# A change to a kernel

A Trainium2 kernel in Tile. Each change is traced through the code before it is run; then its result is given, and at the end why.

## The inputs

From the reference program:

~~~python
D_MODEL = 1024
BATCH = 1
SEQ = 512
DEPTH = 1
GRID_W = 64
N_MEM = 256
HEAD_DIM = 64
NA_HEADS = 6
NA_WIDTH = NA_HEADS * HEAD_DIM
NA_WIN_ROWS = 8
NA_WIN_COLS = 16
RW_HEADS = 6
RW_WIDTH = RW_HEADS * HEAD_DIM
DECAY_LORA = 64
AAA_LORA = 64
GATE_LORA = 128
MEM_HEADS = 4
MEM_WIDTH = MEM_HEADS * HEAD_DIM
N_BRANCH = 3
N_EXPERTS = 16
EC_CAPACITY = 2
EXPERT_FF = 2 * D_MODEL
RMS_EPS = 1e-6
GN_EPS = 64e-5
IN_WIDTHS = (NA_WIDTH, NA_WIDTH, NA_WIDTH, RW_WIDTH, RW_WIDTH, RW_WIDTH, DECAY_LORA, AAA_LORA, GATE_LORA, MEM_WIDTH, D_MODEL, D_MODEL, D_MODEL)
D_IN = sum(IN_WIDTHS)
CHUNK = 64
MIX_A_WIDTH = D_MODEL // 2
MIX_B_WIDTH = D_MODEL - MIX_A_WIDTH
A_GROUPS = 8
A_GROUP_DIM = MIX_A_WIDTH // A_GROUPS
A_BLOCK = 128
B_HEADS = 8
B_HEAD_DIM = MIX_B_WIDTH // B_HEADS
B_LEFT_CHUNKS = 8
B_BAND = (B_LEFT_CHUNKS + 1) * CHUNK
REL_CLIP = 128
PEER_HEADS = 8
PEER_NKEYS = 128
PEER_EXPERTS = PEER_NKEYS * PEER_NKEYS
PEER_QDIM = 256
PEER_HALF = PEER_QDIM // 2
EPS = 1e-6
def setup_inputs(seed=0):
    out = dict(first_inputs(seed))
    for name, value in second_inputs(seed + 1).items():
        if name != "x":
            out[name + "_2"] = value
    return out
def setup_inputs(seed=0):
    import zlib
    import numpy as np
    out = dict(_drawn_inputs(seed))
    spreads = {}
    factors = {'norm_mix_g': 3.11,
     'norm_mem_g': 8.0,
     'na_rpb': 5.493,
     'rw_mu_w': 7.635,
     'rw_w2': 2.843,
     'rw_a0': 3.193,
     'rw_k_k': 27.675,
     'rw_k_a': 4.714,
     'rw_ln_g': 23.326,
     'rw_ln_b': 18.137,
     'norm_ffn_g': 3.375,
     'ln_mix_g_2': 3.97,
     'gmlp_norm_g_2': 20.282,
     'q_norm_g_2': 8.0,
     'k_norm_g_2': 8.0,
     'rel_bias_2': 24.149,
     'ln_ffn_g_2': 64.0,
     'gmlp_b_s_2': 3.545}
    for name, (base, spread) in spreads.items():
        noise = np.random.default_rng([zlib.crc32(name.encode()), seed]).standard_normal(out[name].shape)
        drawn = base * np.exp(spread * noise) if base else spread * noise
        out[name] = jnp.asarray(drawn.astype(out[name].dtype))
    for name, factor in factors.items():
        out[name] = (out[name] * factor).astype(out[name].dtype)
    return out
~~~

## The kernel

This version passes the check below. Parts that the changes do not touch are left out, as marked.

~~~python
import numpy as np
import concourse.bass as bass
import concourse.tile as tile
from concourse import mybir
F32 = mybir.dt.float32
I32 = mybir.dt.int32
U32 = mybir.dt.uint32
F32R = mybir.dt.float32r
AF = mybir.ActivationFunctionType
OP = mybir.AluOpType
AX = mybir.AxisListType
PSUM = bass.MemoryType.PSUM
DRAM = bass.MemoryType.DRAM
NEG = -1e30
LOW = -3.0e38
DEC = float(-np.exp(-0.5))
EPS = 1e-6
VEC = {}
CON = {}
CANDS = [(i, j) for i in range(16) for j in range(16 // (i + 1))]
NCAND = len(CANDS)
def consts():
    p = np.arange(128)
    s, t = p[:, None], p[None, :]
    same = (s // 64 == t // 64).astype(np.float32)
# ... lines 26 to 68 left out
def kblocks(w):
    return np.ascontiguousarray(w.reshape(8, 128, -1, 128).transpose(2, 1, 0, 3).reshape(-1, 128, 1024))
def layout(a):
    d = {}
    f = {k: np.asarray(v) for k, v in a.items()}
    L = lambda n: f[n][0]
# ... lines 75 to 78 left out
    def vec(name, v):
        nonlocal n
        VEC[name] = (n, n + v.shape[1])
        n += v.shape[1]
        cols.append(v)
# ... lines 84 to 141 left out
NAW = [(0, 2), (0, 3), (1, 4), (2, 4)]
class K:
    def __init__(self, tc, I, out):
        self.tc, self.nc, self.I, self.out = tc, tc.nc, I, out
    def run(self):
        tc, nc, I = self.tc, self.nc, self.I
        with tc.tile_pool(name="const", bufs=1) as cp, \
                tc.tile_pool(name="dram", bufs=1, space=DRAM) as dr:
            self.cp, self.dr = cp, dr
            self.cons = {"con": cp.tile([128, I["con"].shape[1]], F32, name="con")}
            nc.sync.dma_start(self.cons["con"], I["con"])
            self.vecs = cp.tile([128, I["vecs"].shape[1]], F32, name="vecs")
# ... lines 154 to 157 left out
            self.x_d = dr.tile([512, 1024], F32, name="x_d")
            self.X = cp.tile([128, 4, 1024], F32, name="X")
            self.phase_a()
            with tc.tile_pool(name="ringb", bufs=9, side="right", reuse_waits="tile") as self.ring:
# ... lines 162 to 164 left out
    def load_cona(self, pool, n="cona"):
        self.cons[n] = pool.tile([128, self.I[n].shape[1]], F32, name=n)
        self.nc.sync.dma_start(self.cons[n], self.I[n])
    def ring_load(self, src, k):
        t = self.ring.tile([128, 4096], F32, name="wt")
        self.nc.sync.dma_start(t, src)
        return t.rearrange("p (k c) -> p k c", k=k)
    def rms(self, x, r, junk):
        nc = self.nc
        nc.scalar.activation(junk, x, AF.Square, scale=1.0 / 32.0, accum_out=r)
        nc.vector.tensor_scalar(r, r, EPS, None, op0=OP.add)
        self.rsq(r)
    def split_T(self, xn, t, hh, hl):
        nc = self.nc
        for g in range(2):
            p = self.pj().rearrange("p (k t) -> p k t", k=4)
            for k in range(4):
                nc.tensor.transpose(p[:, k, :], xn[:, (4 * g + k) * 128:(4 * g + k + 1) * 128], self.ident)
            ks, ts = slice(4 * g, 4 * g + 4), slice(t * 128, t * 128 + 128)
            nc.scalar.copy(hh[:, ks, ts], p)
            nc.vector.tensor_sub(hl[:, ks, ts], p, hh[:, ks, ts])
    def rsq(self, t):
        h = self.C("mhalf")
        if len(t.shape) == 3:
            h = h.unsqueeze(2)
        self.nc.gpsimd.tensor_tensor(t, t, h.to_broadcast(list(t.shape)), op=OP.pow)
    def to_T(self, psum, ptag, src, n, dst, g=None):
        nc = self.nc
        for k in range(8):
            ps = psum.tile([128, 512], F32, name="tp", tag=ptag)
            for t in range(n):
                nc.tensor.transpose(ps[:, t * 128:(t + 1) * 128], src[:, t, k * 128:(k + 1) * 128], self.ident)
            if g is None:
                nc.scalar.copy(dst[:, k, :], ps[:, :n * 128])
            elif k % 2:
                nc.scalar.activation(dst[:, k, :], ps[:, :n * 128], AF.Copy, scale=self.V(g, k))
            else:
                nc.vector.tensor_scalar(dst[:, k, :], ps[:, :n * 128], self.V(g, k), None, op0=OP.mult)
    def softmax(self, pool, s, w, tag, wt=None):
        nc = self.nc
        nm = pool.tile([128, 1], F32, name="nm", bufs=4)
        nc.vector.tensor_reduce(nm, s, axis=AX.X, op=OP.max, negate=True)
        p = pool.tile([128, wt or w], F32, name="p_" + tag, bufs=3)[:, :w]
        sm = pool.tile([128, 1], F32, name="sm", bufs=4)
        nc.scalar.activation(p, s, AF.Exp, bias=nm, accum_out=sm)
        rc = pool.tile([128, 1], F32, name="rc", bufs=4)
        nc.vector.reciprocal(rc, sm)
        nc.vector.tensor_scalar(p, p, rc, None, op0=OP.mult)
        return p
    def phase_a(self):
        tc, nc, I, V, C = self.tc, self.nc, self.I, self.V, self.C
        X = self.X
# ... lines 217 to 220 left out
        self.th_d = self.dr.tile([35, 128, 512], F32, name="th_d")
        with tc.tile_pool(name="a1", bufs=1) as a1:
            self.a1 = a1
            self.aps = tc.alloc_tile_pool(name="awp", bufs=2, space=PSUM)
            a2 = tc.alloc_tile_pool(name="a2", bufs=1)
            self.a2p = a2
            with tc.tile_pool(name="ar", bufs=1, side="right") as ar, \
                    tc.tile_pool(name="arp", bufs=2, space=PSUM, side="right") as arp:
# ... lines 229 to 232 left out
                self.hh = ar.tile([128, 8, 512], F32R, name="hh")
                self.hl = ar.tile([128, 8, 512], F32R, name="hl")
                with tc.tile_pool(name="a0", bufs=1) as a0:
                    gA = self.brow(a0, 4, "gA", nc.scalar)
                    rs = a0.tile([128, 4], F32, name="rs")
                    for t in range(4):
                        xn = a0.tile([128, 1024], F32, name="xn", bufs=2)
# ... lines 240 to 243 left out
                with tc.tile_pool(name="aw", bufs=1) as self.aw:
# ... lines 245 to 247 left out
            with tc.tile_pool(name="mg", bufs=1, reuse_waits="tile") as mgp, \
                    tc.tile_pool(name="amj", bufs=2, space=PSUM, side="right") as self.arp:
                self.mg = mgp.tile([128, 8, 512], F32, name="mg")
                with tc.tile_pool(name="as", bufs=1, side="right", reuse_waits="tile") as self.a_s:
                    with tc.tile_pool(name="an", bufs=1, side="right", reuse_waits="tile") as self.aw:
                        self.a_na_load()
                        self.a_na()
                    with tc.tile_pool(name="am", bufs=1, reuse_waits="tile") as self.aw:
                        self.a_rwout()
                        self.a_mem()
                    with tc.tile_pool(name="ag", bufs=1, reuse_waits="tile") as self.aw:
# ... lines 259 to 261 left out
                with tc.tile_pool(name="ao", bufs=1, side="right", reuse_waits="tile") as self.aw:
                    self.a_out()
            self.aps.release()
    def pj(self, name="pj"):
        return self.arp.tile([128, 512], F32, name=name, tag="pj")
    def proj_blocks(self, b0, evacs, eng=None, src=None):
        nc, I, ar = self.nc, self.I, self.ar
        for n, ev in enumerate(evacs):
            if n % 2 == 0:
                nb = min(2, len(evacs) - n)
                w = ar.tile([128, 2, 8, 128], F32, name="wraw", bufs=2)
# ... lines 273 to 282 left out
    def a_side_proj(self):
        nc, ar = self.nc, self.ar
        def ev(p, f):
            th = ar.tile([128, 512], F32, name="th", bufs=2)
            if f < 22:
                nc.scalar.copy(th, p)
            elif 30 <= f < 38:
                nc.scalar.activation(self.nat(th), self.per(p), AF.Tanh, scale=0.5)
            else:
                nc.scalar.activation(th, p, AF.Tanh, scale=0.5)
            nc.sync.dma_start(self.th_d[f if f < 9 else f - 11], th)
        self.proj_blocks(0, [lambda p, f=f: ev(p, f) for f in range(9)])
        self.proj_blocks(20, [lambda p, f=f: ev(p, f) for f in range(20, 46)])
    def a_na_load(self):
        nc, I, a = self.nc, self.I, self.a_s
        self.yna = a.tile([128, 3, 512], F32, name="yna")
        def ld(name, f, n):
            t = a.tile([128, n, 512], F32, name=name)
            nc.sync.dma_start(t, self.th_d[f:f + n].rearrange("f p t -> p f t"))
            return t
        self.qT, self.kT, vT, self.mqT = ld("naq", 0, 3), ld("nak", 3, 3), ld("navT", 6, 3), ld("mqT", 9, 2)
        self.nv = a.tile([128, 4, 384], F32, name="nav")
# ... lines 305 to 309 left out
    def a_rw_proj(self, a0):
        nc, I, V, C, a1, a2 = self.nc, self.I, self.V, self.C, self.a1, self.a2p
        lat = a0.tile([128, 514], F32, name="lat")
        nc.gpsimd.memset(lat[:, 0:1], 0.0)
        nc.gpsimd.memset(lat[:, 513:514], 0.0)
        self.sg = a1.tile([128, 512], F32, name="sg")
        nat = lambda t: t.rearrange("p (r c) -> p c r", r=8)
        per = lambda t: t.rearrange("p (c r) -> p c r", r=8)
        self.nat, self.per = nat, per
        P = a2.tile([128, 9, 514], F32, name="P")
# ... lines 320 to 322 left out
        def ev(p):
            nc.scalar.activation(nat(self.sg), per(p), AF.Tanh, scale=0.5)
            nc.vector.tensor_scalar(self.sg, self.sg, 0.5, 0.5, op0=OP.mult, op1=OP.add)
        self.proj_blocks(9, [lambda p, i=i: nc.scalar.copy(nat(P[:, i, 1:513]), per(p)) for i in range(9)] +
                         [lambda p: nc.scalar.copy(nat(lat[:, 1:513]), per(p)), ev], eng=nc.vector)
        self.w2 = a2.tile([65, 2, 384], F32, name="w2")
        nc.sync.dma_start(self.w2, I["w2"])
        self.a2 = a2.tile([128, 2, 384], F32, name="a2")
        nc.sync.dma_start(self.a2[64:128], I["a2"])
        self.a0h = a2.tile([128, 6], F32, name="a0h")
        nc.vector.tensor_scalar(self.a0h, V("a0", 0, 6), 0.5, None, op0=OP.mult)
        self.tw, self.dl = [], []
        for d in range(2):
            dl = a2.tile([128, 512], F32, name=f"dl{d}")
# ... lines 337 to 339 left out
            tw = a2.tile([65, 512], F32, name=f"tw{d}")
# ... lines 341 to 344 left out
        self.oka = a2.tile([128, 3], F32, name="oka")
        nc.vector.tensor_scalar(self.oka, V("k_a", 0, 3), -1.0, 1.0, op0=OP.mult, op1=OP.add)
        self.br = a2.tile([128, 3, 128], F32, name="br")
        for hp in range(3):
            nc.vector.tensor_scalar(self.br[:, hp, :], C("bo"), V("r_k", hp), None, op0=OP.mult)
    def a_na(self):
        nc, I, a, ps = self.nc, self.I, self.aw, self.aps
        for hp in range(3):
            nb = [a.tile([128, 1280], F32, name="nab", bufs=2) for _ in range(2)]
# ... lines 354 to 356 left out
            for qt, (k0, k1) in enumerate(NAW):
                n = k1 - k0
                po = ps.tile([128, 128], F32, name="po", tag="rc")
                for r in range(2):
                    rows = slice(r * 64, r * 64 + 64)
                    p = ps.tile([128, 384], F32, name="psc", tag="rw")
                    nc.tensor.matmul(p[:, :n * 128], self.qT[rows, hp, qt * 128:qt * 128 + 128],
                                     self.kT[rows, hp, k0 * 128:k1 * 128], start=True, stop=True)
                    s = a.tile([128, 384], F32, name="nas", bufs=4)
# ... lines 366 to 368 left out
                    pt = ps.tile([128, 384], F32, name="ptr", tag="inv")
                    for j in range(n):
                        nc.tensor.transpose(pt[:, j * 128:j * 128 + 128], pr[:, j * 128:j * 128 + 128], self.ident)
                    pT = a.tile([128, 384], F32, name="napt", bufs=3)
# ... lines 373 to 379 left out
    def a_mem(self):
        nc, I, a, ps = self.nc, self.I, self.aw, self.aps
        mm = a.tile([128, 2, 1024], F32, name="memx")
        nc.sync.dma_start(mm, I["mem"].rearrange("(t p) d -> p t d", p=128))
        rs = a.tile([128, 2], F32, name="rs_m")
        for t in range(2):
            jk = a.tile([128, 1024], F32, name="junk")
            self.rms(mm[:, t, :], rs[:, t:t + 1], jk)
            nc.vector.tensor_scalar(mm[:, t, :], mm[:, t, :], rs[:, t:t + 1], None, op0=OP.mult)
        mT = a.tile([128, 8, 256], F32, name="memT")
        self.to_T(ps, "inv", mm, 2, mT, "g_mem")
        w = a.tile([128, 8, 512], F32, name="wmem")
        nc.sync.dma_start(w, I["w_mem_kv"].rearrange("(k p) c -> p k c", p=128))
        mk = a.tile([128, 2, 256], F32, name="mk")
        mv = a.tile([128, 2, 256], F32, name="mv")
# ... lines 395 to 403 left out
        for hp in range(2):
            po = self.pj("pom")
            for r in range(2):
                rows = slice(r * 64, r * 64 + 64)
                pT = a.tile([128, 2, 512], F32, name="mpT", bufs=2)
                for qt in range(4):
                    p = ps.tile([128, 384], F32, name="psc", tag="rw")
                    nc.tensor.matmul(p[:, :256], self.mqT[rows, hp, qt * 128:qt * 128 + 128], mk[rows, hp, :], start=True, stop=True)
                    s = a.tile([128, 384], F32, name="nas", bufs=4)[:, :256]
                    nc.vector.tensor_scalar(s, p[:, :256], 0.125, None, op0=OP.mult)
                    pr = self.softmax(a, s, 256, "na2")
                    pt = ps.tile([128, 384], F32, name="ptr", tag="inv")
# ... lines 416 to 422 left out
    def a_merge(self, name, f0, nk, y, first):
        nc, I, aw = self.nc, self.I, self.aw
        wb = aw.tile([128, 3, 1024], F32, name="wb", bufs=2)
        nc.sync.dma_start(wb[:, :nk, :], I["w_b_" + name].rearrange("(k p) c -> p k c", p=128))
        for f in range(8):
            th = aw.tile([128, 512], F32, name="gth", bufs=4)
# ... lines 429 to 438 left out
    def a_rwkv(self):
        self.S = {}
# ... lines 441 to 444 left out
        W = {}
# ... lines 446 to 454 left out
    def wt(self, name, bufs=1):
        return self.aw.tile([128, 3, 128], F32, name=name, bufs=bufs)
    def rp(self, name, tag="rw"):
        return self.aps.tile([128, 3, 128], F32, name=name, tag=tag)
    def rw_window(self, d, w):
        nc, V, C, aw = self.nc, self.V, self.C, self.aw
        P = self.P
# ... lines 462 to 464 left out
        M = aw.tile([128, 9, 128], F32, name="M")
# ... lines 466 to 476 left out
        for hp in range(3):
            nc.tensor.matmul(pi[:, hp, :], lw[:, hp, :], tri[:, d * 256:d * 256 + 128], start=True, stop=True)
        E = self.wt("E")
        nc.scalar.activation(E, pi, AF.Exp)
        e0 = 63 if d == 0 else 0
        mt = aw.tile([128, 3, 2], F32, name="mt", bufs=4)
# ... lines 483 to 486 left out
        for hp in range(3):
# ... lines 488 to 491 left out
        for hp in range(3):
# ... lines 493 to 495 left out
        for hp in range(3):
# ... lines 497 to 500 left out
        for hp in range(3):
# ... lines 502 to 505 left out
        for hp in range(3):
            nc.tensor.matmul(pnf[:, 2 * hp:2 * hp + 2], sq[:, hp, :], C("hsel"), start=True, stop=True)
        nrm = aw.tile([128, 6], F32, name="nrm")
# ... lines 509 to 513 left out
        nrt = aw.tile([6, 128], F32, name="nrt")
        nc.vector.tensor_copy(nrt, pnf[0:6, 0:128])
        pn = self.rp("pnb")
        for hp in range(3):
            nc.tensor.matmul(pn[:, hp, :], C("hbc")[0:6, hp * 128:hp * 128 + 128], nrt, start=True, stop=True)
        nc.vector.tensor_mul(kk, kk, pn)
        AR = aw.tile([128, 3, 2, 2, 64], F32, name="AR", bufs=2)
# ... lines 521 to 524 left out
        bt = aw.tile([128, 3, 2, 64], F32, name="bt")
# ... lines 526 to 528 left out
        for hp in range(3):
# ... lines 530 to 535 left out
        for hp in range(3):
# ... lines 537 to 544 left out
        KB = aw.tile([128, 2, 3, 128], F32, name="KB", bufs=2)
        UV = aw.tile([128, 2, 3, 128], F32, name="UV", bufs=2)
# ... lines 547 to 553 left out
        for hp in range(3):
            nc.tensor.transpose(pt[:, hp, :], bt[:, hp].rearrange("p c t -> p (c t)"), self.ident)
        for c in range(2):
            o = (1 - c) * 64
            nc.scalar.copy(KB[o:o + 64, c], pt[o:o + 64])
        am = C("am")[:, d * 128:d * 128 + 128]
        A = aw.tile([128, 2, 2, 3, 2, 64], F32, name="A", bufs=2)
        for c in range(2):
            for rr in range(2):
                pa = self.rp("pa")
                for hp in range(3):
                    for lhs, o in ((bt[rr * 64:rr * 64 + 64, hp, 1 - c, :], (1 - c) * 64),
                                   (kt[rr * 64:rr * 64 + 64, hp, c * 64:c * 64 + 64], c * 64)):
                        nc.tensor.matmul(pa[o:o + 64, hp, :], lhs,
                                         AR[rr * 64:rr * 64 + 64, hp, c, :, :], start=True, stop=True)
                nc.vector.tensor_mul(A[:, c, rr].rearrange("p h a t -> p h (a t)"), pa,
                                     am[:, None, :].to_broadcast([128, 3, 128]))
        return dict(mt=mt, AR=AR, KB=KB, UV=UV, A=A, w=w, d=d)
    def rw_inv(self, W):
        nc, C, aw = self.nc, self.C, self.aw
        A, d = W["A"], W["d"]
        lm, bm = C("lm"), C("bm")
        msk = lambda l: lm[:, (d * 2 + l - 4) * 64:(d * 2 + l - 3) * 64][:, None, :].to_broadcast([128, 6, 64])
        T = aw.tile([128, 6, 64], F32, name="T", bufs=2)
        TT = aw.tile([128, 6, 64], F32, name="TT", bufs=3)
        Q = aw.tile([128, 6, 64], F32, name="Q", bufs=2)
        MT = lambda h, o: A[o:o + 64, 1 - o // 64, h // 3, h % 3, 0, :]
        def mm6(lhs, rhs):
            p = self.aps.tile([128, 6, 64], F32, name="pq", tag="inv")
            for h in range(6):
                for o in (0, 64):
                    nc.tensor.matmul(p[o:o + 64, h, :], lhs(h, o), rhs(h, o), start=True, stop=True)
            return p
        of = lambda t: (lambda h, o: t[o:o + 64, h, :])
        for o in (0, 64):
            m = A[o:o + 64, 1 - o // 64].rearrange("p r h a t -> p (r h) a t")[:, :, 0, :]
            (nc.vector, nc.gpsimd)[o // 64].tensor_mul(Q[o:o + 64], m, bm[o:o + 64][:, None, :].to_broadcast([64, 6, 64]))
        Mc = aw.tile([128, 6, 16], F32, name="Mc", bufs=2)
        nc.vector.tensor_reduce(Mc, Q.rearrange("p h (b t) -> p h t b", b=4), axis=AX.X, op=OP.add)
        T6 = aw.tile([128, 6, 16], F32, name="T6", bufs=2)
        nc.gpsimd.tensor_copy(T6, C("i16")[:, None, :].to_broadcast([128, 6, 16]))
        us = list(range(15)) if d == 0 else list(range(15, 0, -1))
        for g in range(3):
            Mx = aw.tile([128, 5, 96], F32, name="Mx", bufs=2)
            for i, uu in enumerate(us[5 * g:5 * g + 5]):
                nc.scalar.activation(Mx[:, i, :], Mc.rearrange("p h t -> p (h t)"), AF.Copy, scale=C("i16")[:, uu:uu + 1])
            pR = self.aps.tile([128, 5, 6, 16], F32, name="pR", tag="inv")
            nc.tensor.matmul(pR.rearrange("p u h t -> p (u h t)"), C("b16"), Mx.rearrange("p u m -> p (u m)"), start=True, stop=True)
            for i, uu in enumerate(us[5 * g:5 * g + 5]):
                ts = slice(uu + 1, 16) if d == 0 else slice(0, uu)
                n = ts.stop - ts.start
                pr = aw.tile([128, 6, 16], F32, name="pr", bufs=2)
                nc.vector.tensor_mul(pr[:, :, :n], pR[:, i, :, ts], T6[:, :, uu:uu + 1].to_broadcast([128, 6, n]))
                nc.vector.tensor_add(T6[:, :, ts], T6[:, :, ts], pr[:, :, :n])
        nc.vector.tensor_mul(TT.rearrange("p h (b t) -> p h b t", b=4), T6[:, :, None, :].to_broadcast([128, 6, 4, 16]),
                             bm.rearrange("p (b t) -> p b t", b=4)[:, None, :, :].to_broadcast([128, 6, 4, 16]))
        p = mm6(of(TT), lambda h, o: C("i64")[o:o + 64])
        nc.scalar.copy(T, p)
# ... lines 612 to 621 left out
    def mvec(self, d, W, c):
        return W["mt"][:, :, c:c + 1]
    def rw_chunk(self, d, W, c, first, last):
        nc, C, aw = self.nc, self.C, self.aw
        o, oc = (1 - c) * 64, c * 64
        A, UV, KB, AR, TT = W["A"], W["UV"], W["KB"], W["AR"], W["TT"]
        if not first:
            Sc, pm = self.S[d]
            m2 = aw.tile([128, 3], F32, name="m2")
            nc.gpsimd.tensor_mul(m2.unsqueeze(2), pm, self.mvec(d, W, c))
            bd = self.wt("bd")
            nc.gpsimd.tensor_mul(bd, m2.unsqueeze(2).to_broadcast([128, 3, 128]),
                                 C("bo")[:, None, :].to_broadcast([128, 3, 128]))
            Sn = self.wt(f"Sn{d}")
            nc.vector.tensor_mul(Sn, Sc, bd)
        pu = self.rp("pu", "rc")
        for hp in range(3):
            if not first:
                nc.tensor.matmul(pu[o:o + 64, hp, :], AR[:, hp, c, 0, :], Sn[:, hp, :], start=True, stop=False)
            for rr in range(2):
                nc.tensor.matmul(pu[o:o + 64, hp, rr * 64:rr * 64 + 64], A[oc:oc + 64, c, rr, hp, 0, :],
                                 UV[oc:oc + 64, c, hp, rr * 64:rr * 64 + 64], start=first, stop=(first or rr == 1))
        Xt = self.wt("Xt", 2)
        nc.vector.tensor_copy(Xt[o:o + 64], pu[o:o + 64])
        pU = self.rp("pU", "rc")
        for hp in range(3):
            for rr in range(2):
                nc.tensor.matmul(pU[o:o + 64, hp, rr * 64:rr * 64 + 64], TT[o:o + 64, rr * 3 + hp, :],
                                 Xt[o:o + 64, hp, rr * 64:rr * 64 + 64], start=True, stop=True)
        nc.vector.tensor_copy(UV[o:o + 64, c], pU[o:o + 64])
        if not last:
            pS = self.rp("pS", "rc")
            for hp in range(3):
                nc.tensor.matmul(pS[:, hp, :], KB[:, c, hp, :], UV[:, c, hp, :], start=True, stop=True)
            Sc = self.wt(f"Sc{d}")
            if first:
                nc.vector.tensor_copy(Sc, pS)
            else:
                nc.vector.tensor_add(Sc, pS, Sn)
            self.S[d] = (Sc, self.mvec(d, W, c))
        py = self.aps.tile([128, 3, 64], F32, name="py", tag="rc")
        for hp in range(3):
            if not first:
                nc.tensor.matmul(py[:, hp, :], Sn[:, hp, :], AR[:, hp, c, 1, :], start=True, stop=False)
            for rr in range(2):
                nc.tensor.matmul(py[rr * 64:rr * 64 + 64, hp, :], UV[:, c, hp, rr * 64:rr * 64 + 64],
                                 A[:, c, rr, hp, 1, :], start=first, stop=True)
        t0 = W["w"] * 128 + c * 64
        Yw = self.Y[:, :, t0:t0 + 64]
        if ("Y", t0) not in self.seen:
            self.seen.add(("Y", t0))
            nc.scalar.copy(Yw, py)
        else:
            nc.vector.tensor_add(Yw, Yw, py)
    def a_rwout(self):
        nc, I, V, C, a = self.nc, self.I, self.V, self.C, self.aw
        g2 = a.tile([128, 384], F32, name="g2")
        nc.sync.dma_start(g2, I["g2"])
        z = self.a_s.tile([128, 3, 512], F32, name="zrw")
        self.zrw = z
        ss = a.tile([128, 4, 6], F32, name="rss")
        yc = a.tile([128, 3, 512], F32, name="yc")
        for hp in range(3):
# ... lines 685 to 687 left out
            y2 = a.tile([128, 512], F32, name="y2", bufs=2)
# ... lines 689 to 697 left out
        sT = a.tile([6, 512], F32, name="rsT")
        nc.vector.tensor_copy(sT, pt[0:6])
        for hp in range(3):
# ... lines 701 to 709 left out
    def out_proj(self, src, mhl, evac):
        nc, a = self.nc, self.aw
        for half in range(2):
            pp = [[self.aps.tile([128, 512], F32, name="pout", tag=self.out_tags[h]) for h in range(2)] for t in range(2)]
            for k in range(8):
                w = a.tile([128, 1024], F32, name="wo", bufs=3)
# ... lines 716 to 718 left out
                for t in range(2):
                    ts = slice((2 * half + t) * 128, (2 * half + t) * 128 + 128)
                    for h in range(2):
                        hs = slice(h * 512, h * 512 + 512)
                        for i, (l, r) in enumerate(((mh, wh), (mh, wl), (ml, wh))):
                            nc.tensor.matmul(pp[t][h], l[:, ts], r[:, hs], start=(k == 0 and i == 0), stop=(k == 7 and i == 2))
            for t in range(2):
                for h in range(2):
                    evac(2 * half + t, slice(h * 512, h * 512 + 512), pp[t][h])
    def a_out(self):
        self.out_tags = ("rw", "inv")
        nc, I, a = self.nc, self.I, self.aw
        mhl = [self.split(a, "mg", self.mg[:, k, :], [128, 512], bufs=8) for k in range(8)]
        xs = []
        for t in range(4):
            xr = a.tile([128, 1024], F32, name="xr", bufs=2)
            nc.sync.dma_start(xr, I["x"][t * 128:t * 128 + 128])
            xs.append(xr)
        self.out_proj(I["w_out"], mhl, lambda t, hs, p: nc.vector.scalar_tensor_tensor(self.X[:, t, hs], p, 0.5, xs[t][:, hs],
                                                                               op0=OP.mult, op1=OP.add))
    def brow(self, pool, i, name, q=None):
        t = pool.tile([128, 1024], F32, name=name)
        (q or self.nc.sync).dma_start(t, self.I["rows"][i:i + 1, :].to_broadcast([128, 1024]))
        return t
    def phase_b(self):
        tc, nc, I, V, C, X = self.tc, self.nc, self.I, self.V, self.C, self.X
        h_d = self.dr.tile([512, 1024], F32, name="h_d")
        with tc.tile_pool(name="b1", bufs=1, reuse_waits="tile") as b1:
            tvp = b1.tile([128, 8], F32, name="tvp")
            idf = b1.tile([128, 8], F32, name="idf")
            idi = b1.tile([128, 8], I32, name="idi")
            with tc.tile_pool(name="bs", bufs=1, reuse_waits="tile") as bs, \
                    tc.tile_pool(name="bps", bufs=2, space=PSUM, reuse_waits="tile") as ps:
                gB = self.brow(bs, 0, "gB", nc.scalar)
                wr = bs.tile([128, 8, 16], F32, name="wr")
                nc.scalar.dma_start(wr, I["w_router"].rearrange("(k p) e -> p k e", p=128))
                pl = ps.tile([128, 4, 16], F32, name="pl", bufs=1)
                pa = ps.tile([128, 512], F32, name="pa", bufs=1)
                st = bs.tile([128, 4, 4], F32, name="st")
                for t in range(4):
                    h2 = bs.tile([128, 1024], F32, name="h2", bufs=4)
# ... lines 760 to 763 left out
                    for g in range(2):
                        pt = ps.tile([128, 4, 128], F32, name="tp")
                        for k in range(4):
                            nc.tensor.transpose(pt[:, k, :], h2[:, (4 * g + k) * 128:(4 * g + k + 1) * 128], self.ident)
                        hT = bs.tile([128, 4, 128], F32, name="h2T", bufs=4)
# ... lines 769 to 772 left out
                    af = bs.tile([128, 16], F32, name="af", bufs=2)
# ... lines 774 to 777 left out
                cur = bs.tile([16, 512], F32, name="afT")
                nc.scalar.copy(cur, pa[0:16, :])
                tv = bs.tile([16, 128], F32, name="tv")
                ti = bs.tile([16, 64], U32, name="ti")
                for r in range(8):
# ... lines 783 to 785 left out
                    if r < 7:
                        nx = bs.tile([16, 512], F32, name="afn", bufs=2)
# ... lines 788 to 790 left out
                tif = bs.tile([16, 128], F32, name="tif")
                for o in (0, 64):
                    nc.vector.tensor_copy(tif[:, o:o + 64], ti)
                pt = ps.tile([128, 2, 16], F32, name="ptt", bufs=1)
# ... lines 795 to 800 left out
            with tc.tile_pool(name="bw", bufs=2, reuse_waits="tile") as bw, \
                    tc.tile_pool(name="cps", bufs=1, space=PSUM, reuse_waits="tile") as ps:
                for p in range(8):
                    xe = bw.tile([128, 1024], F32, name="xe")
                    nc.gpsimd.indirect_dma_start(out=xe, out_offset=None, in_=h_d,
                                                 in_offset=bass.IndirectOffsetOnAxis(ap=idi[:, p:p + 1], axis=0))
                    xT = bw.tile([128, 8, 128], F32, name="xeT")
                    for g in range(2):
                        pt = ps.tile([128, 4, 128], F32, name="pt", tag="t")
# ... lines 810 to 812 left out
                    oh = bw.tile([128, 512], F32, name="oh")
                    nc.vector.tensor_scalar(oh, C("iota"), idf[:, p:p + 1], None, op0=OP.is_equal)
                    pd = [ps.tile([128, 512], F32, name=f"pd{h}", tag="d", bufs=2) for h in range(2)]
                    last = p == 7
                    acts = []
                    def down(c, wd):
                        aT = acts[c]
                        for k in range(4):
                            for h in range(2):
                                for e in range(2):
                                    nc.tensor.matmul(pd[h][e * 64:e * 64 + 64], aT[:, k, e * 64:e * 64 + 64],
                                                     wd[e][:, k, h * 512:h * 512 + 512], start=(c == 0 and k == 0),
                                                     stop=(c == 3 and k == 3))
                    for c in range(4):
# ... lines 827 to 829 left out
                        pg = ps.tile([128, 512], F32, name="pg", tag="g", bufs=2)
                        pu = ps.tile([128, 512], F32, name="pu", tag="u", bufs=2)
# ... lines 832 to 836 left out
                        sg = bw.tile([128, 512], F32, name="sg")
                        nc.scalar.activation(sg, pg, AF.Silu)
                        nc.vector.tensor_mul(sg, sg, pu)
                        pt = ps.tile([128, 4, 128], F32, name="pt", tag="t")
                        for k in range(4):
                            nc.tensor.transpose(pt[:, k, :], sg[:, k * 128:k * 128 + 128], self.ident)
                        aT = bw.tile([128, 4, 128], F32, name="aT", bufs=4)
# ... lines 844 to 847 left out
                    if last:
                        for c in range(4):
                            tt = [self.ring.tile([128, 4096], F32, name="wt") for e in range(2)]
# ... lines 851 to 857 left out
                    for h in range(2):
                        ye = bw.tile([128, 512], F32, name=f"ye{h}")
                        nc.scalar.activation(ye, pd[h], AF.Copy, scale=tvp[:, p:p + 1])
                        yes.append(ye)
                    for t in range(4):
                        for h in range(2):
                            tag = ("g", "u")[h] if p == 7 else "s"
                            po = ps.tile([128, 512], F32, name="po", tag=tag, bufs=1 + (p == 7))
# ... lines 866 to 868 left out
    def phase_c(self):
        tc, nc, I, V, C, X = self.tc, self.nc, self.I, self.V, self.C, self.X
        with tc.tile_pool(name="c1", bufs=1) as c1, tc.tile_pool(name="cps", bufs=2, space=PSUM) as ps, \
                tc.tile_pool(name="cpj", bufs=2, space=PSUM, side="right") as self.arp:
            self.aps = ps
            self.load_cona(c1, "conc")
            ah = c1.tile([128, 8, 512], F32R, name="ah")
            al = c1.tile([128, 8, 512], F32R, name="al")
            q, kk = (c1.tile([128, 4, 512], F32, name="b" + n) for n in "qk")
            bv = c1.tile([128, 4, 512], F32, name="bv")
            with tc.tile_pool(name="c2", bufs=1, side="right") as c2:
                self.ar = c2
                with tc.tile_pool(name="cn", bufs=1) as cn:
                    self.c_norm(cn, c2)
                with tc.tile_pool(name="cg", bufs=1, reuse_waits="tile") as cg:
# ... lines 884 to 887 left out
            with tc.tile_pool(name="c3", bufs=1, side="right", reuse_waits="tile") as self.aw:
# ... lines 889 to 891 left out
    def c_norm(self, cn, c2):
# ... lines 893 to 895 left out
        self.hh = c2.tile([128, 8, 512], F32R, name="hh")
        self.hl = c2.tile([128, 8, 512], F32R, name="hl")
        gFM = cn.tile([128, 1024], F32, name="gFM")
        nc.vector.tensor_mul(gFM, gF, gM)
        st = cn.tile([128, 4, 2], F32, name="st")
        for t in range(4):
            x, r = X[:, t, :], st[:, t, :]
            xn = cn.tile([128, 1024], F32, name="xn", bufs=2)
            xg = cn.tile([128, 1024], F32, name="xg", bufs=4)
# ... lines 905 to 913 left out
    def tok_proj(self, pool, b0, dst, func=AF.Copy):
        nc = self.nc
        vT = pool.tile([128, 4, 512], F32, name="vT", tag="uT")
        self.proj_blocks(b0, [lambda p, f=f: nc.scalar.activation(vT[:, f, :], p, func) for f in range(4)], src=self.I["w_in2"])
        for t in range(4):
            p = self.pj()
            for f in range(4):
                nc.tensor.transpose(p[:, f * 128:f * 128 + 128], vT[:, f, t * 128:t * 128 + 128], self.ident)
            (nc.vector.tensor_copy if t % 2 else nc.scalar.copy)(dst[:, t, :], p)
    def c_qk(self, c1, q, kk):
        nc, I, V, C, ps, c2 = self.nc, self.I, self.V, self.C, self.aps, self.ar
        for c0, g, dst in ((8, "qn", q), (12, "kn", kk)):
            ss = c1.tile([128, 4, 8], F32, name="ss", bufs=2)
            def ev(p, f):
                nc.vector.tensor_copy(dst[:, f, :], p)
                sq = c1.tile([128, 512], F32, name="bsq", bufs=2)
                nc.scalar.activation(sq, p, AF.Square, scale=0.125)
                pn = ps.tile([128, 4, 2], F32, name="pn", tag="po")
                for t in range(4):
                    nc.tensor.matmul(pn[:, t, :], sq[:, t * 128:t * 128 + 128], C("hsel"), start=True, stop=True)
                nc.vector.tensor_scalar(ss[:, :, 2 * f:2 * f + 2], pn, EPS, None, op0=OP.add)
            self.proj_blocks(c0, [lambda p, f=f: ev(p, f) for f in range(4)], eng=nc.vector, src=I["w_in2"])
            self.rsq(ss.rearrange("p t h -> p (t h)"))
            pt = ps.tile([128, 4, 128], F32, name="ptn", tag="po")
            for t in range(4):
                nc.tensor.transpose(pt[0:8, t, :], ss[:, t, :], self.ident)
            sT = c1.tile([8, 512], F32, name="sT")
            nc.vector.tensor_copy(sT, pt[0:8].rearrange("p t i -> p (t i)"))
            for f in range(4):
                p = ps.tile([128, 512], F32, name="pnb", tag="po")
                nc.tensor.matmul(p, C("hbc8")[0:8, f * 128:f * 128 + 128], sT, start=True, stop=True)
                nc.vector.scalar_tensor_tensor(dst[:, f, :], dst[:, f, :], V(g), p, op0=OP.mult, op1=OP.mult)
    def c_gmlp(self, c1, ah, al):
        nc, I, C = self.nc, self.I, self.C
        vv = c1.tile([128, 4, 512], F32, name="vv")
        gv = c1.tile([128, 512], F32, name="gv")
        nc.sync.dma_start(gv, I["gn_v"].to_broadcast([128, 512]))
        gws = c1.tile([128, 8, 128], F32, name="gws")
        nc.sync.dma_start(gws, I["gws"])
        nc.gpsimd.memset(gws[64:128, :, 0:64], 0.0)
        gbs = c1.tile([128, 4, 128], F32, name="gbs")
        for g in range(8):
            nc.sync.dma_start(gbs[(g % 2) * 64:(g % 2) * 64 + 64, g // 2, :], I["gbs"][g:g + 1, :].to_broadcast([64, 128]))
        mv = c1.tile([128, 4], F32, name="mv")
        self.tok_proj(c1, 4, vv, AF.Gelu_apprx_tanh)
        for t in range(4):
            jk = c1.tile([128, 512], F32, name="at")
# ... lines 961 to 966 left out
        uT = c1.tile([128, 4, 512], F32, name="uT")
        self.proj_blocks(0, [lambda p, f=f: nc.scalar.activation(uT[:, f, :], p, AF.Gelu_apprx_tanh) for f in range(4)],
                         src=I["w_in2"])
        for f in range(4):
# ... lines 971 to 976 left out
            at = c1.tile([128, 512], F32, name="at")
# ... lines 978 to 982 left out
    def c_attn(self, c1, q, kk, bv, ah, al):
        nc, I, V, ps = self.nc, self.I, self.V, self.aps
        for f in range(4):
            relb = c1.tile([128, 2, 256], F32, name="relb", bufs=2)
            nc.sync.dma_start(relb, I["relb"][:, 2 * f:2 * f + 2, :])
            for t in range(4):
                n = t + 1
                po = ps.tile([128, 128], F32, name="po", tag="po")
                for r in range(2):
                    h = 2 * f + r
                    rows = slice(r * 64, r * 64 + 64)
                    p = ps.tile([128, 512], F32, name="psc", tag="sc")
                    nc.tensor.matmul(p[:, :n * 128], q[rows, f, t * 128:t * 128 + 128], kk[rows, f, 0:n * 128], start=True, stop=True)
                    s = c1.tile([128, 512], F32, name="bs", bufs=3)
# ... lines 997 to 1003 left out
                    pt = ps.tile([128, 512], F32, name="ptr", tag="tr")
                    for j in range(n):
                        nc.tensor.transpose(pt[:, j * 128:j * 128 + 128], pr[:, j * 128:j * 128 + 128], self.ident)
                    pT = c1.tile([128, 512], F32, name="bpt", bufs=3)
# ... lines 1008 to 1014 left out
    def split(self, pool, name, src, shape, bufs=2, eng=None, hi_eng=None):
        nc = self.nc
        hi = pool.tile(shape, F32R, name=name + "h", bufs=bufs)
        lo = pool.tile(shape, F32R, name=name + "l", bufs=bufs)
        if hi_eng is None:
            nc.scalar.copy(hi, src)
        else:
            hi_eng.tensor_copy(hi, src)
        (eng or nc.vector).tensor_sub(lo, src, hi)
        return hi, lo
    def phase_d(self):
        tc, nc, I, V, C, X = self.tc, self.nc, self.I, self.V, self.C, self.X
        ND, LA, NB, GL = 384, 25, 4, 5
        NH, NR = 16, 27
        parked = [LA + i * (128 - LA) // (NH + NR) for i in range(NH + NR)]
        g_d = self.dr.tile([128, 128, ND], F32, name="g_d")
        x_d = self.x_d
        self.w_d = self.dr.tile([32, 128, ND, 4], F32, name="w_d")
        with tc.tile_pool(name="d1", bufs=1) as d1, tc.tile_pool(name="hps", bufs=2, space=PSUM) as hps:
            hh = d1.tile([128, 8, 512], F32R, name="hTh")
            hl = d1.tile([128, 8, 512], F32R, name="hTl")
            x3 = d1.tile([128, 1024], F32, name="x3")
            h3 = d1.tile([128, 1024], F32, name="h3")
            hv = d1.tile([128, 128], F32, name="hv")
            self.eix = [d1.tile([128, 128], I32, name=f"eix{i}") for i in range(2)]
            self.g3 = d1.tile([128, 128], F32, name="g3")
            self.one = d1.tile([128, 1], F32, name="one")
            nc.gpsimd.memset(self.one, 1.0)
            def h_mms(s, G, eng):
                u = d1.tile([128, 8, 128], F32, name="uraw", bufs=3)
                nc.sync.dma_start(u.rearrange("p k e -> p (k e)"), I["put"][s])
                uh, ul = self.split(d1, "u", u, [128, 8, 128], eng=eng, bufs=3)
                p = hps.tile([128, ND], F32, name="ph")
                n = 0
                for k in range(8):
                    for l, r in ((uh, hh), (uh, hl), (ul, hh)):
                        nc.tensor.matmul(p, l[:, k, :], r[:, k, 0:ND], start=(n == 0), stop=(n == 23))
                        n += 1
                        yield
                nc.scalar.activation(G, p, AF.Gelu_apprx_tanh)
            def h_step(s, eng=nc.gpsimd):
                G = d1.tile([128, ND], F32, name="G", bufs=LA + 1)
                for _ in h_mms(s, G, eng):
                    pass
                return G
            def park(steps, pool):
                for s in steps:
                    G = pool.tile([128, ND], F32, name="Gp", bufs=2)
                    yield from h_mms(s, G, nc.gpsimd)
                    nc.sync.dma_start(g_d[s], G)
            with tc.tile_pool(name="dk", bufs=1) as dk, tc.tile_pool(name="kps", bufs=3, space=PSUM) as ps:
                self.ei = dk.tile([128, 4, 128], F32, name="ei")
                self.gt = dk.tile([128, 4, 128], F32, name="gt")
                self.arp = ps
                with tc.tile_pool(name="dn", bufs=1) as dn:
                    self.d_norm(dn, hh, hl, x3, h3)
                with tc.tile_pool(name="dq", bufs=1, reuse_waits="tile") as dq:
# ... lines 1072 to 1075 left out
                with tc.tile_pool(name="dt", bufs=1, reuse_waits="tile") as dt:
# ... lines 1077 to 1082 left out
            def gather(tab, q):
                i = q % 6
                u = X[:, i, :] if i < 4 else xg[:, i - 4, :]
                nc.gpsimd.indirect_dma_start(out=u, out_offset=None, in_=tab,
                                             in_offset=bass.IndirectOffsetOnAxis(ap=self.eix[q // 128][:, q % 128:q % 128 + 1], axis=0))
                return u
            with tc.tile_pool(name="dg", bufs=1) as dg, tc.tile_pool(name="yps", bufs=1, space=PSUM) as yps:
                xg = dg.tile([128, 2, 1024], F32, name="xg")
# ... lines 1091 to 1093 left out
                def dot(q):
                    u = ug.pop(q)
                    if q < 128:
                        nc.vector.scalar_tensor_tensor(u, u, 1.0, h3, op0=OP.mult, op1=OP.mult, accum_out=hv[:, q:q + 1])
                        if q == 127:
                            nc.scalar.activation(hv, hv, AF.Gelu_apprx_tanh)
                            nc.vector.tensor_mul(hv, hv, self.g3)
                    else:
                        nc.vector.scalar_tensor_tensor(x3, u, hv[:, q - 128:q - 127], x3, op0=OP.mult, op1=OP.add)
                pY = [[yps.tile([128, 512], F32, name=f"pY{t}{h}") for h in range(2)] for t in range(3)]
                def v_split(s):
                    vr = dg.tile([128, 1024], F32, name="vraw", bufs=3)
                    nc.sync.dma_start(vr, I["pv"][s * 128:s * 128 + 128, :])
                    return self.split(dg, "v", vr, [128, 1024], bufs=3)
                def turn(q):
                    ug[q] = gather(I["pu"] if q < 128 else I["pv"], q)
                    if q >= GL:
                        dot(q - GL)
                with tc.manual_schedule(engines={mybir.EngineType.DVE}):
                    nxt = v_split(0)
                    for s in range(128):
                        if s % NB == 0:
                            wb = dg.tile([128, ND, NB], F32, name="wb", bufs=2)
                            nc.sync.dma_start(wb, self.w_d[s // NB])
                        qs = list(range(done(s), done(s + 1)))
                        A = dg.tile([128, ND], F32, name="A", bufs=2)
# ... lines 1120 to 1131 left out
                        if s + LA in parked:
                            Gs[s + LA] = d1.tile([128, ND], F32, name="G", bufs=LA + 1)
# ... lines 1134 to 1141 left out
                for t in range(3):
                    xr = dg.tile([128, 1024], F32, name="vraw", bufs=3)
# ... lines 1144 to 1147 left out
    def d_norm(self, dq, hh, hl, x3, h3):
        nc, I, X, C = self.nc, self.I, self.X, self.C
        gG = self.brow(dq, 2, "gG")
        nc.sync.dma_start(self.x_d.rearrange("(t p) d -> p t d", p=128), X)
        nc.gpsimd.tensor_copy(x3, X[:, 3, :])
        rs = dq.tile([128, 4], F32, name="rs")
        for t in range(4):
            h4 = h3 if t == 3 else dq.tile([128, 1024], F32, name="h4", bufs=2)
            self.rms(X[:, t, :], rs[:, t:t + 1], h4)
            nc.vector.scalar_tensor_tensor(h4, X[:, t, :], rs[:, t:t + 1], gG, op0=OP.mult, op1=OP.mult)
            self.split_T(h4, t, hh, hl)
    def d_query(self, dq, ps, hh, hl):
        nc, I, X, C = self.nc, self.I, self.X, self.C
        sub = dq.tile([128, 16, 128], F32, name="sub")
        nc.sync.dma_start(sub, I["subk"])
        best = dq.tile([128, 4, 8, 16], F32, name="best")
        for g in range(8):
            qT = dq.tile([128, 2, 512], F32, name="qT", bufs=2)
            for j in range(2):
                w = dq.tile([128, 8, 128], F32, name="wq", bufs=3)
                nc.sync.dma_start(w.rearrange("p k c -> p (k c)"), I["w_q"][2 * g + j])
                wh, wl = self.split(dq, "wq", w, [128, 8, 128], bufs=2)
                p = ps.tile([128, 512], F32, name="pj", tag="pj")
# ... lines 1171 to 1176 left out
            st = dq.tile([128, 4, 2, 16], F32, name="st", bufs=2)
            it = dq.tile([128, 4, 2, 16], F32, name="it", bufs=2)
            iu = dq.tile([128, 4, 2, 16], U32, name="iu", bufs=2)
            for half in range(2):
                p = ps.tile([128, 2, 2, 128], F32, name="psc", tag="tr")
# ... lines 1182 to 1185 left out
                sc = dq.tile([128, 2, 2, 128], F32, name="sc", bufs=2)
# ... lines 1187 to 1191 left out
            cd = dq.tile([128, 4, NCAND], F32, name="cd", bufs=2)
            ci = dq.tile([128, 4, NCAND], F32, name="ci", bufs=2)
            i1 = dq.tile([128, 4, 16], F32, name="i1", bufs=2)
# ... lines 1195 to 1202 left out
            pos = dq.tile([128, 4, 16], F32, name="pos", bufs=2)
            pu = dq.tile([128, 4, 16], U32, name="pu", bufs=2)
# ... lines 1205 to 1207 left out
            for t in range(4):
                eq = dq.tile([128, 16, NCAND], F32, name="eq")
# ... lines 1210 to 1215 left out
        hi = dq.tile([128, 128], I32, name="ehi")
# ... lines 1217 to 1224 left out
        sm = dq.tile([128, 32], F32, name="smg")
# ... lines 1226 to 1229 left out
    def d_gates(self, dt, ps, t):
        nc, C = self.nc, self.C
        e_i = dt.tile([128, 128], I32, name="e_i")
        a_i = dt.tile([128, 2, 128], I32, name="a_i")
        f_i = dt.tile([128, 2, 128], F32, name="f_i")
# ... lines 1235 to 1238 left out
        p = ps.tile([128, 3, 128], F32, name="ptr", tag="tr")
        for j, src in enumerate((f_i[:, 0, :], f_i[:, 1, :], self.gt[:, t, :])):
            nc.tensor.transpose(p[:, j, :], src, self.ident)
        tr = dt.tile([128, 3, 128], F32, name="trs", bufs=2)
        nc.vector.tensor_copy(tr, p)
        n1 = dt.tile([128, 128], F32, name="n1", bufs=2)
        nc.scalar.activation(n1, p[:, 0, :], AF.Copy, scale=-1.0)
        io = C("iota")[:, 0:128]
        for q in range(4):
            ws = dt.tile([128, 32, 32, 4], F32, name="wst", bufs=2)
            for j in range(8):
                o1 = dt.tile([128, 4, 128], F32, name="o1", bufs=3)
                o2 = dt.tile([128, 4, 128], F32, name="o2", bufs=3)
# ... lines 1252 to 1260 left out
                p = ps.tile([128, 4, 32, 4], F32, name="pw", tag=("pj", "tr")[j % 2])
# ... lines 1262 to 1270 left out
    def top16(self, pool, s, vals, iu, n):
        nc = self.nc
        s2 = pool.tile([128, n], F32, name=f"s2_{n}", bufs=2)
        nc.vector.max(vals[:, 0:8], s)
        nc.vector.max_index(iu[:, 0:8], vals[:, 0:8], s)
        nc.vector.match_replace(s2, vals[:, 0:8], s, LOW)
        nc.vector.max(vals[:, 8:16], s2)
        nc.vector.max_index(iu[:, 8:16], vals[:, 8:16], s2)
def kernel(**inputs):
# ... lines 1280 to 1283 left out
    arrays, aps = {}, {}
    for name, a in lay.items():
        arrays[f"in_{name}_dram"] = a
        aps[name] = nc.dram_tensor(f"in_{name}_dram", a.shape, mybir.dt.from_np(a.dtype), kind="ExternalInput").ap()
    out = nc.dram_tensor("out_0_dram", (512, 1024), F32, kind="ExternalOutput").ap()
# ... lines 1289 to 1293 left out
~~~

## The check

Each version is built for the chip and then run in the instruction-level simulator with its race detector on. The run must end, and the outputs must be finite and agree with the reference within bounds. A version can fail by a data race, a semaphore race, a deadlock, NaN or inf, wrong values, a read of memory that it has not written, or a refusal by the build. The simulator fills memory that was never written with NaN and refuses most reads of bytes that still belong to an earlier tile. Tile gives a tile its slot at its first write; tiles of one tag take their slots in the order in which the code first writes them, while other ready work may be reordered; a deadlock over slots is found when the kernel is built. The race detector takes semaphore waits and drains, with what follows from them, as order. Queue order serves between TensorE's matmuls and transposes, except in the row-tile case below; on another engine it does not order a compute instruction's write after an earlier compute instruction's read, whatever the distance. It also counts as data races, when nothing orders them, two engines on one PSUM bank and 32-partition quadrant, reads included; two matmuls from different row tiles of one tiling mode into one bank and quadrant; and two Pool instructions in which different Q7 cores both read or both write the same 16 partitions, the cores being counted from each operand's start partition. A wait on an engine's compute instruction covers its earlier compute instructions. Most reads of SBUF or PSUM bytes last written under another tensor's name are refused, padding included.

## Change 1, to the kernel above

~~~diff
--- before.py
+++ after.py
@@ -633,7 +633,11 @@
             nc.gpsimd.tensor_mul(bd, m2.unsqueeze(2).to_broadcast([128, 3, 128]),
                                  C("bo")[:, None, :].to_broadcast([128, 3, 128]))
             Sn = self.wt(f"Sn{d}")
-            nc.vector.tensor_mul(Sn, Sc, bd)
+            nc.vector.tensor_mul(Sn.rearrange("p h (r v) -> p h r v", r=2), Sc[:, :, None, :].to_broadcast([128, 3, 2, 64]),
+                                 bd.rearrange("p h (r v) -> p h r v", r=2))
+            Sm = aw.tile([128, 3, 64], F32, name=f"Sm{d}")
+            nc.gpsimd.tensor_mul(Sm, Sc, m2.unsqueeze(2).to_broadcast([128, 3, 64]))
+        half = [slice(0, 64), slice(64, 128)]
         pu = self.rp("pu", "rc")
         for hp in range(3):
             if not first:
@@ -650,22 +654,23 @@
                                  Xt[o:o + 64, hp, rr * 64:rr * 64 + 64], start=True, stop=True)
         nc.vector.tensor_copy(UV[o:o + 64, c], pU[o:o + 64])
         if not last:
-            pS = self.rp("pS", "rc")
+            pS = self.aps.tile([128, 3, 64], F32, name="pS", tag="rc")
             for hp in range(3):
-                nc.tensor.matmul(pS[:, hp, :], KB[:, c, hp, :], UV[:, c, hp, :], start=True, stop=True)
-            Sc = self.wt(f"Sc{d}")
+                for r in half:
+                    nc.tensor.matmul(pS[r, hp, :], KB[:, c, hp, r], UV[:, c, hp, r], start=True, stop=True)
+            Sc = aw.tile([128, 3, 64], F32, name=f"Sc{d}")
             if first:
                 nc.vector.tensor_copy(Sc, pS)
             else:
-                nc.vector.tensor_add(Sc, pS, Sn)
+                nc.vector.tensor_add(Sc, pS, Sm)
             self.S[d] = (Sc, self.mvec(d, W, c))
         py = self.aps.tile([128, 3, 64], F32, name="py", tag="rc")
         for hp in range(3):
             if not first:
-                nc.tensor.matmul(py[:, hp, :], Sn[:, hp, :], AR[:, hp, c, 1, :], start=True, stop=False)
-            for rr in range(2):
-                nc.tensor.matmul(py[rr * 64:rr * 64 + 64, hp, :], UV[:, c, hp, rr * 64:rr * 64 + 64],
-                                 A[:, c, rr, hp, 1, :], start=first, stop=True)
+                for r in half:
+                    nc.tensor.matmul(py[r, hp, :], Sn[r, hp, r], AR[r, hp, c, 1, :], start=True, stop=False)
+            for r in half:
+                nc.tensor.matmul(py[r, hp, :], UV[:, c, hp, r], A[:, c, r.start // 64, hp, 1, :], start=first, stop=True)
         t0 = W["w"] * 128 + c * 64
         Yw = self.Y[:, :, t0:t0 + 64]
         if ("Y", t0) not in self.seen:
~~~

### Trace

1. The diff, all in `rw_chunk`:
- Hunk 1a: `Sn` ([128,3,128], tag `Sn{d}`) is now the compact `Sc` broadcast over r=2, times `bd`, on VectorE.
- Hunk 1b: new SBUF tile `Sm{d}` [128,3,64], bufs 1, written on GpSimd from `Sc` and `m2`. New list `half`.
- Hunk 2a: `pS` becomes [128,3,64] in PSUM tag "rc", with two matmuls per hp into partition halves.
- Hunk 2b: `Sc{d}` shrinks to [128,3,64], and the add takes `Sm` in place of `Sn`.
- Hunk 2c: the first `py` matmul is split in two, with operands `Sn[r, hp, r]` and `AR[r, hp, c, 1, :]`. The second loop is rewritten over `half`.

2. Algebra of the compact state. Old `pS[:, hp, :]` = KBᵀ·UV, a [128,128] product. `bd` is `m2` times `C("bo")`. The definition of "bo" is left out of `consts`. The rewrite is exact if "bo" is ones on the two 64×64 diagonal blocks and zero elsewhere, and the verdict below does not rest on that. New `pS[r, hp, :]` = `KB[:, c, hp, r]`ᵀ·`UV[:, c, hp, r]`, which is the diagonal block r of the old product. New `Sn[p,h,r,v]` = `Sc[p,h,v]`·`bd[p,h,r,v]`, which puts that block back at its columns under such a mask. `Sm` = `Sc`·`m2` is the diagonal part of `Sn` in compact form. The shapes agree: [128,3,2,64] on all three operands of the multiply, and [128,3,64] on all three of the add.

3. `Sm`: writer, reader, engine. It is written under `if not first` and read in the `else` of `if first` under `if not last`, so every read has a write in the same call. On the last chunk it is written and never read, which only costs a slot. All operands of the GpSimd multiply are in SBUF, so no PSUM rule is touched. Its Pool neighbours are the `m2` and `bd` multiplies. All of them start at partition 0 and span 128 partitions, so core k handles partitions 16k..16k+15 in each and no two cores meet on the same 16 partitions. The read of `m2` after its write is a tile dependency that Tile turns into a wait.

4. Slots. `Sc{d}` has bufs 1. The new `Sc` is first written by `tensor_add(Sc, pS, Sm)` and needs the old `Sc` released. The readers of the old `Sc` are the `Sn` multiply and the `Sm` multiply. Neither depends on the new `Sc`. The next `Sm{d}` needs this one released, and its last reader is that same add, which also produces the `Sc` that the next `Sm` reads. The chain runs forward with no cycle. SBUF use: `Sc` drops 768 B per partition for each d, and `Sm` adds 768 B for each d, so the net change is zero. In PSUM, `pS` is 768 B padded to one bank in the unchanged tag "rc".

5. `pS` matmuls. For hp=0, r=0:64 has K=128 and M=64, writing partitions 0–63, columns 0–63. r=64:128 writes partitions 64–127, same columns. For hp=2 the columns are 128–191. Each is `start=True, stop=True` and nothing accumulates, so cleared bits do no harm. The two halves are different column tiles on disjoint quadrants with operands spanning all 128 rows, so no row tiles are involved. All 128×192 elements are written before the VectorE read, which has one PSUM input only.

6. `py` matmuls for a non-first chunk, in issue order, all into the one bank of `py`:
- hp=0, M1: operands on partitions 0–63, tile 64×64 at (row 0, col 0), output partitions 0–63, start=True.
- hp=0, M2: operands on partitions 64–127, tile 64×64 at (row 64, col 64), output partitions 64–127, start=True.
- hp=0, M3 and M4: `UV[:, c, hp, r]`, K=128, M=64, tile 128×64 at row 0, outputs 0–63 and 64–127, start=False.
- hp=1 and hp=2 repeat this at columns 64–127 and 128–191.

7. Do M1 and M2 collide as different row tiles? They are different row tiles of one tiling mode in one bank. The check counts such a pair only on the same bank and quadrant. M1 writes quadrants 0–1 and M2 writes quadrants 2–3. Across hp=0, 1, 2, every row-0 64×64 matmul lands in quadrants 0–1 and every row-64 one in quadrants 2–3. No pair within the 64×64 mode shares a quadrant.

8. Do M2 and M4 collide? Both write partitions 64–127, columns of the same hp. M2 sits at row 64 in the 64×64 mode and M4 at row 0 in the 128×64 mode. The bank rule of the check speaks of one tiling mode, and these are two modes. The separate sentence, that queue order serves between TensorE's matmuls and transposes except in the row-tile case, remains. M4 spans rows 0–127 and so occupies the rows that M2 uses. The Trainium skill, page "TensorE: Matmul & The Clock Gate", states that matmuls start and end in program order and that concurrency arises between distinct row groups. M4 overlaps M2's row groups, so the two are not side-by-side row tiles, and issue order serves. The unchanged `pu` group has the same mix with c=1 (K=128 first, then operands at `oc`=64 into one output). That agrees with this reading, though the argument rests on the overlap.

9. Written-bits of `py`. The Trainium skill, page "PSUM — Partial Sum Buffer", says a start matmul clears the bits over the bank on the quadrants it writes, and leaves the data. M1 clears quadrants 0–1 and sets its columns. M2 clears quadrants 2–3 only, so M1's bits survive. M3 and M4 find their bits set and add. At hp=1, M1 and M2 clear the bits of hp=0, whose group is already complete. For the first chunk, M3 and M4 carry start=True and write both halves alone. The values match the old K=128 matmul, which summed the same diagonal block plus the masked terms.

10. The order between `py` and the previous tenant of its "rc" slot (`pU`, or `pu` on the last chunk, with two buffers) passes through the VectorE copy and the tile release. The 64×64 matmuls of `pU` are therefore ordered before M1 and M2 by waits. The callers in `a_rwkv` and the writers of `KB`, `UV` and `AR` in `rw_window` are partly left out. The diff reads the same bytes of them as before.

11. Weighing. No fault is certain. The riskiest new access is M2, `nc.tensor.matmul(py[r, hp, :], Sn[r, hp, r], AR[r, hp, c, 1, :], start=True, stop=False)` at row 64. It is closed against M1 by the output slice `py[r, hp, :]`, which keeps each row tile in its own quadrants, and against M4 by the full-height operand `UV[:, c, hp, r]`. What remains is the chance that the detector treats the mode change of step 8 as unordered, and the unseen "bo". The forecast is that the version passes.

Verdict before the run: it passes the check (chance of passing: 80 in 100).

### Result

The version passed the check. It also gave the right result on a Trainium2 chip.

## Why change 1 passed

A near version failed with a data race:

~~~text
PsumBankConflict: PSUM bank conflict (core 0): PE WRITE(pu_1322) and the earlier PE WRITE(pu_1322) both use PSUM bank 4, partitions 0-31, and nothing orders them: the earlier instruction is PE instruction #646 and engine PE is only synchronized with PE instructions through #635. PSUM collision: two Tensor Engine matmuls from different row tiles (stationary operands at SBUF partitions 0 and 64, tiling mode 64x64) write the same PSUM bank quadrant (partitions 0-63 and 0-63) without ordering. The PE array runs different row tiles of one tiling mode concurrently; on trn2 this is NRT error 1004 (PSUM_COLLISION) at 4 or more fp32 columns per matmul and silently wrong sums at 1-2 columns.
[cut]
~~~

From that version to this one (the hunks that bear on the fault; 2 others are left out):

~~~diff
--- before.py
+++ after.py
@@ -630,14 +630,20 @@
             m2 = aw.tile([128, 3], F32, name="m2")
             nc.gpsimd.tensor_mul(m2.unsqueeze(2), pm, self.mvec(d, W, c))
-            Sn = aw.tile([128, 3, 64], F32, name=f"Sn{d}")
-            nc.vector.tensor_mul(Sn, Sc, m2.unsqueeze(2).to_broadcast([128, 3, 64]))
+            bd = self.wt("bd")
+            nc.gpsimd.tensor_mul(bd, m2.unsqueeze(2).to_broadcast([128, 3, 128]),
+                                 C("bo")[:, None, :].to_broadcast([128, 3, 128]))
+            Sn = self.wt(f"Sn{d}")
+            nc.vector.tensor_mul(Sn.rearrange("p h (r v) -> p h r v", r=2), Sc[:, :, None, :].to_broadcast([128, 3, 2, 64]),
+                                 bd.rearrange("p h (r v) -> p h r v", r=2))
+            Sm = aw.tile([128, 3, 64], F32, name=f"Sm{d}")
+            nc.gpsimd.tensor_mul(Sm, Sc, m2.unsqueeze(2).to_broadcast([128, 3, 64]))
         half = [slice(0, 64), slice(64, 128)]
         pu = self.rp("pu", "rc")
         for hp in range(3):
-            for r in half:
-                if not first:
-                    nc.tensor.matmul(pu[o:o + 64, hp, r], AR[r, hp, c, 0, :], Sn[r, hp, :], start=True, stop=False)
-                nc.tensor.matmul(pu[o:o + 64, hp, r], A[oc:oc + 64, c, r.start // 64, hp, 0, :], UV[oc:oc + 64, c, hp, r],
-                                 start=first, stop=True)
+            if not first:
+                nc.tensor.matmul(pu[o:o + 64, hp, :], AR[:, hp, c, 0, :], Sn[:, hp, :], start=True, stop=False)
+            for rr in range(2):
+                nc.tensor.matmul(pu[o:o + 64, hp, rr * 64:rr * 64 + 64], A[oc:oc + 64, c, rr, hp, 0, :],
+                                 UV[oc:oc + 64, c, hp, rr * 64:rr * 64 + 64], start=first, stop=(first or rr == 1))
         Xt = self.wt("Xt", 2)
         nc.vector.tensor_copy(Xt[o:o + 64], pu[o:o + 64])
~~~

The risk was two 64x64 matmuls from different row tiles writing one PSUM bank. The deciding rule is in the message, and the Trainium skill ("PSUM — Partial Sum Buffer") reports it as measured: row tiles of one tiling mode collide on one bank and quadrant.

The near version kept `Sn` compact and split `pu` into `matmul(pu[o:o + 64, hp, r], AR[r, ...], Sn[r, hp, :])`, where `r` moves operand rows and output columns but not output partitions. Partitions 0-63 mean `o` = 0, so `c` = 1 and `oc` = 64. The pair is likely `AR[0:64]` against the following `A[64:128]` matmul or against `AR[64:128]`. At 64 columns the message predicts error 1004 on a chip (not run).

This version rebuilds `Sn` at [128,3,128] through `Sc[:, :, None, :].to_broadcast([128, 3, 2, 64])` times `bd`. So `AR[:, hp, c, 0, :]` stays K=128, and every 64x64 matmul of one `pu` sits at row `oc`.

In `matmul(py[r, hp, :], Sn[r, hp, r], ...)`, `r` also selects output partitions: row 0 writes quadrants 0-1, row 64 writes quadrants 2-3.

The same page quotes AWS as barring row tiles from a whole bank, which is wider than the message's quadrant. The `py` pair shares a bank, and the chip run gave the right result.

The trace in hindsight. Step 7 decided it, by separating the `py` row tiles by quadrant.

Step 2, "the verdict below does not rest on that", is false: correct values need the left-out "bo" to be block-diagonal ones, and step 9 uses that. The pass supports it.

Step 10, "`pU` are therefore ordered before M1 and M2 by waits", fails on the last chunk. By that step's own slot guess, `py` follows `pu` there, while `pU` holds the other bank.

Step 8's row-overlap argument was an inference. The pass shows that the detector accepts the change of tiling mode. Steps 7 and 11 left AWS's bank-wide wording unweighed.

To carry over. When a K=128 matmul is split into K=64 halves at SBUF partitions 0 and 64, list the row tile, tiling mode, bank and output partitions of every matmul into that PSUM tile. Halves that differ only in output columns of one bank collide when nothing orders them, so check that the slice also moves the output partitions, or order the two.
